# A change to a kernel

A Trainium2 kernel in raw Bass. Each change is traced through the code before it is run; then its result is given, and at the end why.

## The inputs

From the reference program:

~~~python
D_MODEL = 1024
BATCH = 1
SEQ = 1024
DEPTH = 1
CHUNK = 64
CONV_WIDTH = D_MODEL
CONV_GROUPS = 16
CONV_K = 3
LRU_WIDTH = D_MODEL
LRU_HEADS = 16
LRU_HEAD_DIM = LRU_WIDTH // LRU_HEADS
LRU_CONV_K = 4
LRU_C = 8.0
D_FF = ((-(-8 * D_MODEL // 3)) + 255) // 256 * 256
RMS_EPS = 1e-6
IN_WIDTHS = (CONV_WIDTH, CONV_WIDTH, CONV_WIDTH, LRU_WIDTH, LRU_WIDTH, D_MODEL, D_MODEL)
IN_TOTAL = sum(IN_WIDTHS)
SPLIT_POINTS = tuple(int(v) for v in np.cumsum(IN_WIDTHS)[:-1])
D_MIX = 2 * D_MODEL
SSD_WIDTH = D_MIX // 2
SSD_HEAD_DIM = 64
SSD_HEADS = SSD_WIDTH // SSD_HEAD_DIM
SSD_GROUPS = 2
SSD_STATE = 128
SSD_CONV = 4
SSD_XBC = SSD_WIDTH + 2 * SSD_GROUPS * SSD_STATE
ML_WIDTH = D_MIX - SSD_WIDTH
ML_HEADS = 8
ML_HEAD_DIM = ML_WIDTH // ML_HEADS
ML_CONV = 4
IN_COLS = (SSD_WIDTH + SSD_XBC + SSD_HEADS) + (4 * ML_WIDTH + 2 * ML_HEADS)
MOE_GROUPS = 4
EXPERTS_PER_GROUP = 8
N_EXPERTS = MOE_GROUPS * EXPERTS_PER_GROUP
TOP_K = 2
D_EXPERT = D_MODEL // 2
EPS = 1e-6
def setup_inputs(seed=0):
    out = dict(first_inputs(seed))
    for name, value in second_inputs(seed + 1).items():
        if name != "x":
            out[name + "_2"] = value
    return out
def setup_inputs(seed=0):
    import zlib
    import numpy as np
    out = dict(_drawn_inputs(seed))
    spreads = {}
    factors = {'lru_ba': 8.0,
     'lru_bx': 6.587,
     'gate_bias': 4.955,
     'ml_conv_b_2': 4.792,
     'ml_i_bias_2': 64.0,
     'ml_norm_w_2': 3.8,
     'router_g_b_2': 11.458,
     'router_e_b_2': 12.808,
     'norm_f_w_2': 8.193,
     'ssd_conv_b_2': 3.663,
     'ssd_norm_w_2': 4.361,
     'norm2_w_2': 3.383}
    for name, (base, spread) in spreads.items():
        noise = np.random.default_rng([zlib.crc32(name.encode()), seed]).standard_normal(out[name].shape)
        drawn = base * np.exp(spread * noise) if base else spread * noise
        out[name] = __import__('jax').numpy.asarray(drawn.astype(out[name].dtype))
    for name, factor in factors.items():
        out[name] = (out[name] * factor).astype(out[name].dtype)
    return out
~~~

## The kernel

This version passes the check below. Parts that the changes do not touch are left out, as marked.

~~~python
from contextlib import ExitStack
import concourse.bass as bass
from concourse import mybir
F32 = mybir.dt.float32
F32R = mybir.dt.float32r
I32 = mybir.dt.int32
U32 = mybir.dt.uint32
ACT = mybir.ActivationFunctionType
ALU = mybir.AluOpType
AX = mybir.AxisListType.X
P = 128
EPS = 1e-6
# ... lines 13 to 25 left out
    def __init__(self, eng, sem, per=0):
        self.eng, self.sem, self.per, self.base, self.n = eng, sem, per, 0, 0
# ... lines 28 to 34 left out
    def link(self, ins):
        self.inc(ins)
        self.wait()
# ... lines 38 to 48 left out
    def sem(self, name):
        s = self.nc.alloc_semaphore(name)
        USED.append(s)
        return s
# ... lines 53 to 57 left out
    def take(self, name, shape, dt=F32):
        n = 4
        for s in shape[1:]:
            n *= s
        t = self.nc.alloc_sbuf_tensor_at(name, shape, dt, offset=self.at)
        self.at += -(-n // 32) * 32
        assert self.at <= self.end, name
        return t
# ... lines 66 to 68 left out
def f32(ap):
    return ap.bitcast(F32)
# ... lines 71 to 87 left out
def norm_parts(nc, c, tag, x_tm, gain_row, out_hl, x_dram=None, x_out=None, row_gain=None, rows_out=None, x_ready=None,
# ... lines 89 to 115 left out
    s_hi = c.sem(f"{tag}_high")
    s_lo = c.sem(f"{tag}_low")
# ... lines 118 to 211 left out
    def low(dve, t):
        dve.wait_ge(s_hi, t + 1)
        nc.vector.tensor_tensor(out_hl[:, 1, :, t * P:(t + 1) * P], big.xg[:, t % 2],
                                f32(out_hl[:, 0, :, t * P:(t + 1) * P]), ALU.subtract).then_inc(s_lo, 1)
# ... lines 216 to 231 left out
        loads, _, on_pool, (_, measure), scale, high, (_, invert), gained, low, turn = norm_parts(
            nc, c, tag, x_tm, gain_row, out_hl, x_dram)
        block = ctx.enter_context(nc.Block(no_gpsimd_drain=True))
        @block.sync
        def _(sp):
            loads(sp)
            for j in range(first.N):
                sp.dma_start(first.stage[:, j], first.w_v[:, :, first.order[j], 0, :]).then_inc(first.loaded[j], 16)
        @block.gpsimd
        def _(pool):
            on_pool(pool)
        @block.scalar
        def _(act):
            def w_high(j):
                act.wait_ge(first.loaded[j], 16)
                nc.scalar.activation(first.w_hl[j][:, 0], first.stage[:, j], ACT.Copy).then_inc(first.s_hi, 1)
            for t in range(tiles):
                measure(act, t)
                if t >= 1:
                    scale(act, t - 1)
                if t >= 2:
                    high(act, t - 2)
            scale(act, tiles - 1)
            high(act, tiles - 2)
            w_high(0)
            high(act, tiles - 1)
            w_high(1)
# ... lines 259 to 276 left out
        def _(pe):
            for t in range(tiles):
                turn(pe, t)
def mm3(nc, out, w_hl, x_hl, first, last):
    nc.tensor.matmul(out, w_hl[0], x_hl[0], start=first, stop=False)
    nc.tensor.matmul(out, w_hl[0], x_hl[1], start=False, stop=False)
    return nc.tensor.matmul(out, w_hl[1], x_hl[0], start=False, stop=last)
# ... lines 284 to 288 left out
    first.stage = c.sb("m1_stage", [P, 3, KT, P])
    first.w_hl = [c.sb(f"m1_w_hl{s}", [P, 2, KT, P], F32R) for s in range(3)]
    first.w_v = A.w_in[0].rearrange("(k p) (j f m) -> p k j f m", p=P, m=P, f=FT)
    first.loaded = c.sems("m1_w_loaded", 3)
    first.s_hi, first.s_lo = c.sem("m1_w_high"), c.sem("m1_w_low")
# ... lines 294 to 298 left out
    nxt.stage = c.sb("mg_stage", [P, 2, KT, P])
    nxt.w_hl = [c.sb(f"mg_w_hl{s}", [P, 2, KT, P], F32R) for s in range(2)]
# ... lines 301 to 305 left out
def first_mixers(nc, A, h_hl, scr, first, nxt):
    S, D = A.x.shape[1], A.x.shape[2]
    KT, FT, HALF = D // P, D // P, S // 2
# ... lines 309 to 316 left out
    with ExitStack() as ctx:
        c = Core(nc, ctx)
        stage, w_hl, w_v = first.stage, first.w_hl, first.w_v
# ... lines 320 to 341 left out
        loaded, s_hi, s_lo, s_mm = first.loaded, first.s_hi, first.s_lo, c.sem("m1_products")
# ... lines 343 to 353 left out
        block = ctx.enter_context(nc.Block(no_gpsimd_drain=True))
# ... lines 355 to 578 left out
    nxt.stage = room.take("wo_stage", [P, nxt.NS, w_v.shape[2] // 2])
    nxt.s_w = c.sems("wo_w_loaded", nxt.NS)
    return nxt
def merge_mixers(nc, A, scr, hl, pre, nxt):
    S, D = A.x.shape[1], A.x.shape[2]
    KT, HALF = D // P, S // 2
    with ExitStack() as ctx:
# ... lines 586 to 590 left out
        stage, w_hl, w_v = pre.stage, pre.w_hl, pre.w_v
# ... lines 592 to 596 left out
        block = ctx.enter_context(nc.Block(no_gpsimd_drain=True))
# ... lines 598 to 601 left out
        def _(sp):
            for what, n in order + sum(later, []):
                if n < (2 if what == "w" else NY):
                    continue
                if what == "w":
                    q, m = divmod(n, KT)
                    wait(sp, s_wl, n - 1)
                    sp.dma_start(stage[:, n % 2], w_v[q][:, :, m, :]).then_inc(w_in[n % 2], 16)
                else:
                    wait(sp, s_yl, n - NY + 1)
                    sp.dma_start(ystage[:, n % NY], (scr.ya if n < KT else scr.yb)[n % KT]).then_inc(y_in[n % NY], 16)
            sp.wait_ge(s_yl, 2 * KT)
            for n in range(nxt.NS):
                h, k = divmod(n, KT)
                sp.dma_start(nxt.stage[:, n], nxt.w_v[:, k, h * HALF:(h + 1) * HALF]).then_inc(nxt.s_w[n], 16)
        @block.gpsimd
        def _(pool):
            for n in range(2 * KT):
                wait(pool, s_read, min(n - 1, KT))
                wait(pool, s_sum, n - 1 - KT)
                pool.dma_start(sg[:, n % 2], (scr.sga if n < KT else scr.sgb)[n % KT]).then_inc(g_in[n % 2], 16)
# ... lines 623 to 648 left out
        def _(dve):
            v = nc.vector
            def low(what, n):
                if what == "w":
                    if n < 2:
                        return
                    dve.wait_ge(s_wh, n + 1)
                    v.tensor_tensor(w_hl[n % 2][:, 1], stage[:, n % 2], f32(w_hl[n % 2][:, 0]), ALU.subtract).then_inc(s_wl, 1)
                else:
                    dst, k = ysplit[n]
                    dve.wait_ge(s_yh, n + 1)
                    v.tensor_tensor(dst[:, 1, k], ystage[:, n % NY], f32(dst[:, 0, k]), ALU.subtract).then_inc(s_yl, 1)
# ... lines 661 to 685 left out
        def _(pe):
            for t in range(2 * KT):
                pe.wait_ge(s_wl, t + 1)
                wait(pe, s_read, t - 1)
                x_hl = hl if t < KT else yb_hl
                for k in range(KT):
                    if t % KT == 0:
                        pe.wait_ge(s_yl, (t // KT) * KT + k + 1)
                    for h in range(2):
                        last = mm3(nc, ps[t % 2][:, h], (w_hl[t % 2][:, 0, k], w_hl[t % 2][:, 1, k]),
                                   (x_hl[:, 0, k, h * HALF:(h + 1) * HALF], x_hl[:, 1, k, h * HALF:(h + 1) * HALF]),
                                   k == 0, k == KT - 1)
                last.then_inc(s_mm, 1)
def add_product(nc, tag, x_tm, hl, pre, x_dram, norm, ahead=None):
    tiles, D = x_tm.shape[1], x_tm.shape[2]
    HALF, K = D // 2, hl.shape[2]
    NB, NS, w_v = 4, pre.NS, pre.w_v
    with ExitStack() as ctx:
        c = Core(nc, ctx)
        stage = pre.stage
        at_w = nc.sbuf_base
        w_hl = [c.sb(f"{tag}_w_hl{h}", [P, 2, K, HALF], F32R) for h in range(2)]
# ... lines 708 to 718 left out
        s_hi, s_lo, s_mm, s_add = c.sem(f"{tag}_w_high"), c.sem(f"{tag}_w_low"), c.sem(f"{tag}_products"), c.sem(f"{tag}_added")
# ... lines 720 to 723 left out
        block = ctx.enter_context(nc.Block(no_gpsimd_drain=True))
        @block.sync
        def _(sp):
            for n in range(NS, 2 * K):
                h, k = divmod(n, K)
                wait(sp, s_lo, n - NS + 1)
                sp.dma_start(stage[:, n % NS], w_v[:, k, h * HALF:(h + 1) * HALF]).then_inc(s_w[n % NS], 16)
            for t in range(tiles):
                sp.dma_start(x_tm[:, t], x_dram[t * P:(t + 1) * P, :]).then_inc(s_x[t], 16)
            if norm is not None:
                loads(sp)
                stores(sp)
            if ahead is not None:
                sp.wait_ge(s_mm, 2 * tiles - 1)
                for n in range(2):
                    sp.dma_start(raw[n][:], ahead.w_v[n][:, :, 0, :]).then_inc(ahead.w_in[n], 16)
# ... lines 740 to 746 left out
        def _(pool):
            if norm is not None:
                on_pool(pool)
        @block.scalar
        def _(act):
            for n in range(2 * K):
                h, k = divmod(n, K)
                act.wait_ge(s_w[n % NS], 16 * (n // NS + 1))
                nc.scalar.activation(w_hl[h][:, 0, k], stage[:, n % NS], ACT.Copy).then_inc(s_hi, 1)
# ... lines 756 to 767 left out
        def _(dve):
            for n in range(2 * K):
                h, k = divmod(n, K)
                dve.wait_ge(s_hi, n + 1)
                nc.vector.tensor_tensor(w_hl[h][:, 1, k], stage[:, n % NS], f32(w_hl[h][:, 0, k]), ALU.subtract).then_inc(s_lo, 1)
# ... lines 773 to 792 left out
        def _(pe):
            for t in range(tiles):
                tok = slice(t * P, (t + 1) * P)
# ... lines 796 to 808 left out
def first_weights(nc, c, A, at):
# ... lines 810 to 812 left out
    pre.s_hi, pre.s_lo = c.sems("ff_w_high", 3), c.sems("ff_w_low", 3)
# ... lines 814 to 816 left out
def row_weights(nc, c, A):
# ... lines 818 to 821 left out
    rows.stage = c.ctx.enter_context(nc.sbuf_tensor("pj_stage", [P, rows.NS, half], F32, side="right"))
    rows.s_w = c.sems("pj_w_loaded", rows.NS)
    return rows
def feed_forward(nc, A, x_tm, hl, pre, s_add, tail, rows, done):
    tiles, D = x_tm.shape[1], x_tm.shape[2]
    S = tiles * P
    KT, HALF = D // P, 512
# ... lines 829 to 832 left out
    with ExitStack() as ctx:
# ... lines 834 to 844 left out
        w_in, s_hi, s_lo = pre.w_in, pre.s_hi, pre.s_lo
# ... lines 846 to 848 left out
        block = ctx.enter_context(nc.Block(no_gpsimd_drain=True))
# ... lines 850 to 853 left out
        def _(sp):
            def step(i):
                for b in range(2):
                    f = 2 * i + b
                    for n in range(2):
                        if f:
                            wait(sp, s_lo[n], f)
                            sp.dma_start(stage2[n], w_v[n][:, :, f, :]).then_inc(w_in[n], 16)
                    wait(sp, s_lo[2], f)
                    sp.dma_start(st[:, 2], wd_v[:, f, :]).then_inc(w_in[2], 16)
            for i in range(NF // 2):
                step(i)
            norm_loads(sp)
            for n in range(rows.NS):
                sp.dma_start(rows.stage[:, n], rows.w[0][:, n]).then_inc(rows.s_w[n], 16)
        @block.gpsimd
        def _(pool):
            norm_pool(pool)
            retire_semaphores(nc, done)
        @block.scalar
        def _(act):
            def high(n, f, b):
# ... lines 876 to 880 left out
                if n < 2:
                    nc.scalar.activation(wg_hl[n][b][:, 0], stage2[n], ACT.Copy).then_inc(s_hi[n], 1)
                else:
                    nc.scalar.activation(wd_hl[b][:, 0], st[:, 2], ACT.Copy).then_inc(s_hi[2], 1)
# ... lines 885 to 905 left out
        def _(dve):
            v = nc.vector
            def low(n, f, b):
                dve.wait_ge(s_hi[n], f + 1)
                if n < 2:
                    v.tensor_tensor(wg_hl[n][b][:, 1], stage2[n], f32(wg_hl[n][b][:, 0]), ALU.subtract).then_inc(s_lo[n], 1)
                else:
                    v.tensor_tensor(wd_hl[b][:, 1], st[:, 2], f32(wd_hl[b][:, 0]), ALU.subtract).then_inc(s_lo[2], 1)
# ... lines 914 to 928 left out
            def step(i, last=False):
                for b in range(2):
# ... lines 931 to 943 left out
                    v.tensor_tensor(a_hl[b][:, 1], act_f[:], f32(a_hl[b][:, 0]), ALU.subtract).then_inc(s_al, 1)
# ... lines 945 to 948 left out
        def _(pe):
            def down(f, b):
                pe.wait_ge(s_al, f + 1)
                pe.wait_ge(s_lo[2], f + 1)
                for g in range(ND):
                    t, h = divmod(g, 2)
                    tok = slice(t * P, (t + 1) * P)
# ... lines 956 to 974 left out
            def down_two(f):
                pe.wait_ge(s_lo[2], f + 2)
                pe.wait_ge(s_al, f + 2)
                for g in range(ND):
                    t, h = divmod(g, 2)
                    tok = slice(t * P, (t + 1) * P)
# ... lines 981 to 989 left out
def narrow_rows(nc, ps, w_hl, hl):
    KT, HALF = hl.shape[2], ps.shape[2]
# ... lines 992 to 1002 left out
def projections(nc, A, x_tm, at, hl, scr, parts, late, EARLY, rows):
    KT, S = hl.shape[2], hl.shape[3]
    T, D, HALF = S // P, KT * P, 512
    NB, NS, NH = 4, 4, 4
# ... lines 1007 to 1014 left out
    row_w, stage, s_w = rows.w, rows.stage, rows.s_w
    NXB, NQK, NO = 12, 2 * HM, HM
    NCV, NCOL = NXB + NQK, NXB + NQK + NO
    K = 4
# ... lines 1019 to 1024 left out
    with ExitStack() as ctx:
        c = Core(nc, ctx)
        (_, stores, _, (measure_first, measure), scale, high, (norm_x, invert), gained, low, turn) = parts
# ... lines 1028 to 1033 left out
        w_hl = [c.sb(f"pj_w_hl{h}", [P, 2, KT, HALF], F32R) for h in range(2)]
        gone = Over(nc, at_w, nc.sbuf_base)
        s_ost = c.sems("pj_out_stored", NB)
        s_hi, s_lo, s_mm, s_out = c.sem("pj_w_high"), c.sem("pj_w_low"), c.sem("pj_products"), c.sem("pj_out_ready")
# ... lines 1038 to 1071 left out
        block = ctx.enter_context(nc.Block(no_gpsimd_drain=True))
# ... lines 1073 to 1154 left out
        def _(act):
            def w_high(n):
# ... lines 1157 to 1162 left out
                nc.scalar.activation(w_dst(h)[:, 0, k], stage[:, n % NS], ACT.Copy).then_inc(s_hi, 1)
# ... lines 1164 to 1242 left out
        def _(dve):
            v, ch = nc.vector, Chain(dve, s_ch)
            conv = Chain(dve, c_dv, K - 1)
            def w_low(n):
                h, k = divmod(n, KT)
                dve.wait_ge(s_hi, n + 1)
                v.tensor_tensor(w_dst(h)[:, 1, k], stage[:, n % NS], f32(w_dst(h)[:, 0, k]), ALU.subtract).then_inc(s_lo, 1)
            def c_low(f):
                b = f % 2
                dve.wait_ge(c_hi, f + 1)
                v.tensor_tensor(cw_hl[b][:, 1], cstage[:, b], f32(cw_hl[b][:, 0]), ALU.subtract).then_inc(c_lo, 1)
# ... lines 1254 to 1311 left out
            v.tensor_tensor(g_hl[:, 1], gstage[:], f32(g_hl[:, 0]), ALU.subtract).then_inc(s_gl, 1)
# ... lines 1313 to 1348 left out
        def _(pe):
            def product(g):
                h, t = divmod(g, T)
                tok = slice(t * P, (t + 1) * P)
# ... lines 1353 to 1417 left out
def ssd_chunks(nc, A, x_tm, at_hl, w2, scr, done):
    NC, H, G, W = scr.T, SSD_HEADS, SSD_GROUPS, 1024
    HG, HD, XT = H // G, W // H, W // P
    GW, HALF = W // G, 512
    with ExitStack() as ctx:
        c = Core(nc, ctx)
        old = Over(nc, at_hl, at_hl + 16 * W * 4)
        upper, ident, ones, after = (c.sb(f"sd_{n}", [P, P]) for n in ("upper", "ident", "ones", "after"))
# ... lines 1426 to 1451 left out
        block = ctx.enter_context(nc.Block(no_gpsimd_drain=True))
# ... lines 1453 to 1567 left out
        def _(dve):
# ... lines 1569 to 1581 left out
            def matrices(k, g):
                dve.wait_ge(a_l, G * k + g + 1)
                m = lt[:, k % 2, g * HG:(g + 1) * HG]
                v.tensor_tensor(m, m, cbm[:, g].unsqueeze(1).to_broadcast([P, HG, P]), ALU.mult).then_inc(d_m, 1)
# ... lines 1586 to 1598 left out
            for k in range(NC):
# ... lines 1600 to 1643 left out
                v.tensor_tensor(yh[:, 1], yt[:], f32(yh[:, 0]), ALU.subtract).then_inc(d_yl, 1)
# ... lines 1645 to 1654 left out
            def take(n):
                if n >= 2:
                    pe.wait_ge(*readers[n - 2])
# ... lines 1658 to 1726 left out
def mlstm_chunks(nc, A, x_tm, hl, scr, done):
    NC, H, D = scr.T, ML_HEADS, P
# ... lines 1729 to 1732 left out
    NJ, QH, HALF, NS = len(TRIPLES), 4, 512, 4
    NE, NGR = A.router_e_w_2.shape[2], A.router_g_w_2.shape[2]
    NL = NE + NGR
    with ExitStack() as ctx:
# ... lines 1737 to 1751 left out
        xn, hrow, stage = later[:, 0], later[:, 1], later[:].rearrange("p a (b n) -> p (a b) n", n=HALF)
# ... lines 1753 to 1771 left out
        (d_cs, d_st6, d_var, d_st, d_ch, d_sc, d_p, d_kw, d_q, d_y, d_yl, d_add, d_lg) = (
            c.sem(f"ml_dve_{n}") for n in ("carry", "stats", "var", "state", "chain", "scale", "p", "kw", "q", "y", "low", "added",
                                           "logits"))
        (n_rs, n_xg, n_lo) = (c.sem(f"n4_{n}") for n in ("rstd_ready", "gained", "low"))
        (g_w, g_st, g_hr) = (c.sem(f"ml_pool_{n}") for n in ("w", "state", "h_rows"))
        block = ctx.enter_context(nc.Block(no_gpsimd_drain=True))
# ... lines 1778 to 1829 left out
        def _(pool):
# ... lines 1831 to 1843 left out
            def causal(k):
# ... lines 1845 to 1847 left out
                nc.gpsimd.tensor_tensor(w[:, b], rows_g[:, b], neg[:].unsqueeze(1).to_broadcast([P, H, P]), ALU.add).then_inc(g_w, 1)
# ... lines 1849 to 1859 left out
            for n in range(KT, NW):
                k = n - KT
                pool.wait_ge(s_whi, n + 1)
                nc.gpsimd.tensor_tensor(hl[:, 1, k, HALF:], stage[:, n % NS], f32(hl[:, 0, k, HALF:]), ALU.subtract).then_inc(s_wlp, 1)
# ... lines 1864 to 1941 left out
        def _(dve):
# ... lines 1943 to 1950 left out
            def variances(k):
# ... lines 1952 to 1958 left out
                ch.inc(v.tensor_tensor(sm[:, DIF], st6[:, :, 1], st6[:, :, 4], ALU.subtract))
# ... lines 1960 to 2000 left out
            def w_low(n):
                h, k = divmod(n, KT)
                cut = slice(h * HALF, (h + 1) * HALF)
                dve.wait_ge(s_whi, n + 1)
                v.tensor_tensor(hl[:, 1, k, cut], stage[:, n % NS], f32(hl[:, 0, k, cut]), ALU.subtract).then_inc(s_wlo, 1)
# ... lines 2006 to 2016 left out
            def gained(t):
# ... lines 2018 to 2022 left out
                v.tensor_tensor(hh[:, 1], xg[:], f32(hh[:, 0]), ALU.subtract).then_inc(n_lo, 1)
# ... lines 2024 to 2031 left out
            def y_low(k):
                dve.wait_ge(a_yh, k + 1)
                v.tensor_tensor(yh[:, 1], yt[:], f32(yh[:, 0]), ALU.subtract).then_inc(d_yl, 1)
# ... lines 2035 to 2043 left out
            for k in range(NC + 3):
# ... lines 2045 to 2063 left out
                if k == 0:
                    dve.wait_ge(s_rhi, 1)
                    v.tensor_tensor(r_hl[:, :, 1], r_st[:], f32(r_hl[:, :, 0]), ALU.subtract).then_inc(s_rlo, 1)
# ... lines 2067 to 2088 left out
            def take(n):
                if n >= 2:
                    pe.wait_ge(*readers[n - 2])
                return n
# ... lines 2093 to 2184 left out
def route(nc, A, hl, scr, c, block, mem):
    T, KT = scr.T, hl.shape[2]
    NE, NGR = A.router_e_w_2.shape[2], A.router_g_w_2.shape[2]
    EG, NL = NE // NGR, NE + NGR
    NT, NX = scr.NT, scr.NX
    MOST = T - 1
    before, ones, ident = c.sb("rt_before", [P, P]), c.sb("rt_ones", [P, P]), mem.ident
    io_i, tok_i = c.sb("rt_iota_i", [P, P], I32), c.sb("rt_token_i", [P, T], I32)
    io, tok = c.sb("rt_iota", [P, P]), c.sb("rt_token", [P, 2, T])
    iom = c.sb("rt_iota_m", [P, NE])
    room = Room(mem.late)
    gl, el = scr.gl[:], scr.el[:]
    ge, gh, gpen, cand4 = (room.take([T, NGR]) for n in range(4))
    el2, cand, oh1, oh2, o, tmp = (room.take([T, NE]) for n in range(6))
    oc = room.take([T + 1, NE])
    s8 = room.take([8, T])
    n_e, nx, xb, xe, dd, one32 = (room.take([NE]) for n in range(6))
    ina, inb = room.take([NX + 1, NE]), room.take([NX + 1, NE])
    more = room.take([NX + 1])
    pair, src, NOWHERE = room.take([NT]), room.take([NT]), float(8 * T * P)
    idx, rank, ddp, jr, q, tl = (room.take([2, T]) for n in range(6))
    in_tile = room.take([T, 2, NT])
    in_slot = mem.xg[:].rearrange("p b (j n) -> p (b j) n", n=P)
    ps_r = mem.ps_a[:, 0:2].rearrange("p a n -> p (a n)").rearrange("p (t n) -> p t n", t=T)
    ps_n, ps_list = mem.ps_x[:, 0, 0:NE], mem.ps_g[:, 0:NT]
    s_id0 = c.sem("rt_ident_steps")
    s_c, s_c0, s_cf = c.sem("rt_consts"), c.sem("rt_const_steps"), c.sem("rt_const_copies")
    s_ch, s_e, s_o, s_rank, s_hot = c.sem("rt_chain"), c.sem("rt_exp"), c.sem("rt_counts_ready"), c.sem("rt_ranked"), c.sem("rt_pair_hot")
    s_e2, s_listed = c.sem("rt_exp_done"), c.sem("rt_listed")
    mem.s_list, mem.s_routed = c.sem("rt_list_ready"), c.sem("rt_routed")
    @block.gpsimd
    def _(pool):
        nc.gpsimd.iota(io_i[:], pattern=[[1, P]], base=0, channel_multiplier=0).then_inc(s_c, 1)
        nc.gpsimd.iota(tok_i[:], pattern=[[P, T]], base=0, channel_multiplier=1).then_inc(s_c, 1)
        identity(nc, pool, mem.s_id, s_id0, ident[:], 0)
        nc.gpsimd.memset(before[:], 1.0).then_inc(s_c0, 1)
        nc.gpsimd.memset(ones[:], 1.0).then_inc(s_c, 1)
        pool.wait_ge(s_c0, 1)
        nc.gpsimd.affine_select(out=before[:], in_=before[:], compare_op=ALU.is_gt, fill=0.0, base=0, pattern=[[1, P]],
                                channel_multiplier=-1).then_inc(s_c, 1)
    @block.vector
    def _(dve):
        v = nc.vector
        dve.wait_ge(s_c, 2)
        v.tensor_copy(io[:], io_i[:]).then_inc(s_cf, 1)
        v.tensor_copy(tok[:, 0], tok_i[:]).then_inc(s_cf, 1)
        dve.wait_ge(s_cf, 2)
        v.tensor_scalar(tok[:, 1], tok[:, 0], float(T * P + 1), None, ALU.add).then_inc(s_cf, 1)
        dve.wait_ge(s_cf, 3)
        v.tensor_scalar(tok[:, 0], tok[:, 0], 1.0, None, ALU.add).then_inc(s_cf, 1)
        v.tensor_scalar(iom[:], io[:, 0:NE], -64.0, None, ALU.add).then_inc(s_cf, 1)
        v.memset(one32, 1.0).then_inc(s_cf, 1)
        v.memset(nx, 0.0).then_inc(s_cf, 1)
        v.memset(jr, 0.0).then_inc(s_cf, 1)
        v.memset(oc[:, 0], 0.0).then_inc(s_cf, 1)
    def chosen():
        @block.scalar
        def _(act):
            act.wait_ge(s_e, 1)
            nc.scalar.activation(ge, ge, ACT.Exp).then_inc(s_e2, 1)
            act.wait_ge(s_e, 2)
            nc.scalar.activation(s8[:, 4], s8[:, 4], ACT.Exp).then_inc(s_e2, 1)
        @block.tensor
        def _(pe):
            pe.wait_ge(s_c, 4)
            pe.wait_ge(s_o, 1)
            nc.tensor.matmul(ps_n, ones[:], oc[:, T], start=True, stop=True).then_inc(s_rank, 1)
            nc.tensor.matmul(ps_r, before[:], o, start=True, stop=False)
            nc.tensor.matmul(ps_r, ones[:], oc[:, 0:T], start=False, stop=True).then_inc(s_rank, 1)
            for j in range(2 * T):
                pe.wait_ge(s_hot, 2 * j + 2)
                last = nc.tensor.matmul(ps_list, in_slot[:, j], in_tile[:, j // 2, j % 2], start=j == 0, stop=j == 2 * T - 1)
            last.then_inc(s_listed, 1)
        @block.vector
        def _(dve):
            v, ch = nc.vector, Chain(dve, s_ch)
            wide = lambda ap, n: ap.unsqueeze(2).to_broadcast([P, T, n])
            rows = lambda ap: ap.unsqueeze(1).to_broadcast([P, T, ap.shape[1]])
            def first_of(vals, top, n, scratch, at, hot):
                ch.link(v.tensor_reduce(top, vals, AX, ALU.max))
                ch.link(v.tensor_tensor(scratch, vals, wide(top, n), ALU.is_equal))
                ch.link(v.scalar_tensor_tensor(scratch, scratch, -64.0, rows(io[:, 0:n]), ALU.mult, ALU.add))
                ch.link(v.tensor_reduce(at, scratch, AX, ALU.min))
                ch.link(v.tensor_tensor(hot, rows(iom[:, 0:n]), wide(at, n), ALU.is_equal))
            dve.wait_ge(s_cf, 9)
            first_of(gl, s8[:, 0], NGR, cand4, s8[:, 1], gh)
            v.tensor_tensor(ge, gl, wide(s8[:, 0], NGR), ALU.subtract).then_inc(s_e, 1)
            per_group = lambda ap: ap.rearrange("p t g -> p (t g)").unsqueeze(2).to_broadcast([P, T * NGR, EG])
            groups = lambda ap: ap.rearrange("p t (g e) -> p (t g) e", e=EG)
            ch.inc(v.tensor_scalar(gpen, gh, -1.0, 1e30, ALU.add, ALU.mult))
            ch.link(v.tensor_tensor(groups(el), groups(el), per_group(gh), ALU.mult))
            ch.link(v.tensor_tensor(groups(el), groups(el), per_group(gpen), ALU.add))
            first_of(el, s8[:, 2], NE, cand, idx[:, 0], oh1)
            ch.link(v.scalar_tensor_tensor(el2, oh1, -2e30, el, ALU.mult, ALU.add))
            first_of(el2, s8[:, 3], NE, cand, idx[:, 1], oh2)
            v.tensor_tensor(s8[:, 4], s8[:, 3], s8[:, 2], ALU.subtract).then_inc(s_e, 1)
            ch.link(v.tensor_tensor(o, oh1, oh2, ALU.add))
            for t in range(T):
                ins = v.tensor_tensor(oc[:, t + 1], oc[:, t], o[:, t], ALU.add)
                if t + 1 < T:
                    ch.link(ins)
                else:
                    ins.then_inc(s_o, 1)
            dve.wait_ge(s_rank, 1)
            ch.link(v.tensor_copy(n_e, ps_n))
            for m in range(1, MOST + 1):
                ch.link(v.scalar_tensor_tensor(nx, n_e, float(P * m), nx, ALU.is_gt, ALU.add))
            ch.link(v.tensor_tensor_scan(xe, one32, nx, 0.0, ALU.mult, ALU.add))
            ch.link(v.tensor_tensor(xb, xe, nx, ALU.subtract))
            ch.link(v.scalar_tensor_tensor(dd, xb, float(NE - 1), io[:, 0:NE], ALU.add, ALU.subtract))
            dve.wait_ge(s_rank, 2)
            for n, hot in enumerate((oh1, oh2)):
                ch.link(v.tensor_tensor(tmp, hot, ps_r, ALU.mult))
                ch.link(v.tensor_reduce(rank[:, n], tmp, AX, ALU.add))
                ch.link(v.tensor_tensor(tmp, hot, rows(dd), ALU.mult))
                ch.link(v.tensor_reduce(ddp[:, n], tmp, AX, ALU.add))
            for m in range(1, MOST + 1):
                ch.link(v.scalar_tensor_tensor(jr, rank, float(P * m), jr, ALU.is_ge, ALU.add))
            ch.inc(v.scalar_tensor_tensor(q, jr, -float(P), rank, ALU.mult, ALU.add))
            ch.link(v.tensor_tensor(ddp, jr, ddp, ALU.add))
            ch.link(v.scalar_tensor_tensor(tl, jr, 0.0, ddp, ALU.is_gt, ALU.mult))
            ch.link(v.scalar_tensor_tensor(tl, idx, 64.0, tl, ALU.add, ALU.add))
            for j in range(2 * T):
                t, n = divmod(j, 2)
                v.tensor_scalar(in_slot[:, j], io[:], q[:, n, t:t + 1], None, ALU.is_equal).then_inc(s_hot, 1)
                v.tensor_scalar(in_tile[:, t, n], io[:, 0:NT], tl[:, n, t:t + 1], tok[:, n, t:t + 1], ALU.is_equal, ALU.mult).then_inc(s_hot, 1)
            dve.wait_ge(s_listed, 1)
            ch.link(v.tensor_scalar(pair, ps_list, 0.0, NOWHERE, ALU.is_equal, ALU.mult))
            ch.link(v.scalar_tensor_tensor(pair, ps_list, -1.0, pair, ALU.add, ALU.add))
            ch.link(v.tensor_scalar(src, pair, float(T * P), -float(T * P), ALU.is_ge, ALU.mult))
            ch.link(v.tensor_tensor(src, src, pair, ALU.add))
            v.tensor_copy(scr.lst[:], src).then_inc(mem.s_list, 1)
            ch.inc(v.tensor_copy(scr.row[:], pair))
            dve.wait_ge(s_e2, 2)
            ch.link(v.tensor_reduce(s8[:, 5], ge, AX, ALU.add))
# ... lines 2320 to 2324 left out
            over = lambda ap: ap.unsqueeze(1).to_broadcast([P, NX + 1, NE])
            jw = io[:, 0:NX + 1].unsqueeze(2).to_broadcast([P, NX + 1, NE])
            ch.inc(v.tensor_tensor(ina, jw, over(xb), ALU.is_ge))
            ch.link(v.tensor_tensor(inb, jw, over(xe), ALU.is_lt))
            ch.link(v.tensor_tensor(ina, ina, inb, ALU.mult))
            ch.link(v.tensor_tensor(ina, ina, over(io[:, 0:NE]), ALU.mult))
            ch.link(v.tensor_reduce(more, ina, AX, ALU.add))
# ... lines 2332 to 2342 left out
    def take(self, shape):
        n = 1
        for s in shape:
            n *= s
        ap = self.ap[:, self.at:self.at + n]
        self.at += n
        assert self.at <= self.ap.shape[1]
        if len(shape) == 1:
            return ap
        if len(shape) == 2:
            return ap.rearrange("p (a b) -> p a b", b=shape[1])
        return ap.rearrange("p (a b c) -> p a b c", b=shape[1], c=shape[2])
def expert_memory(c, A, hl):
    NE, D, F = A.exp_w_gate_2.shape[1:]
    KT, FT, NU, NS = D // P, F // P, 12, 6
    mem = Names()
    mem.stage = c.sb("ex_stage", [P, NS, D])
    old = hl[:].rearrange("p a k s -> p (a k s)")
    mem.w_hl = [c.sb(f"ex_w_hl{u}", [P, 2, D], F32R)[:] for u in range(4)]
    mem.w_hl += [old[:, 2 * D * u:2 * D * (u + 1)].rearrange("p (a n) -> p a n", a=2) for u in range(NU - 4)]
# ... lines 2363 to 2366 left out
    mem.ys = c.sb("ex_ys", [P, 2, D])
# ... lines 2368 to 2374 left out
def experts(nc, A, scr, c, block, mem):
    NE, D, F = A.exp_w_gate_2.shape[1:]
    KT, FT, NU, NS = D // P, F // P, 12, 6
    PAIRS = 2 * scr.T * P
    assert NE % 2 == 0 and F == 512 and D == 1024
    stage, w_hl, xg, xs_hl = mem.stage, mem.w_hl, mem.xg, mem.xs_hl
    silu, act_f, a_hl, ys, ident = mem.silu, mem.act_f, mem.a_hl, mem.ys, mem.ident
    ps_g, ps_u, ps_a, ps_d, ps_x = mem.ps_g, mem.ps_u, mem.ps_a, mem.ps_d, mem.ps_x
    s_w, s_row, s_st = c.sems("ex_w_loaded", NS), c.sems("ex_rows_gathered", 2), c.sems("ex_ys_stored", 2)
    s_hi, s_lo, s_use = c.sem("ex_w_high"), c.sem("ex_w_low"), c.sem("ex_w_used")
# ... lines 2385 to 2396 left out
    slot = lambda e, u: number(e, u) % NS if isinstance(e, int) else (u - 4) % NS
# ... lines 2398 to 2403 left out
    def high(act, e, u):
        s = slot(e, u)
        act.wait_ge(s_w[s], loads(e, u))
        wait(act, s_use, used_before(e, u))
        nc.scalar.activation(w_hl[u][:, 0], stage[:, s], ACT.Copy).then_inc(s_hi, 1)
    def low(dve, e, u):
        dve.wait_ge(s_hi, number(e, u) + 1)
        nc.vector.tensor_tensor(w_hl[u][:, 1], stage[:, slot(e, u)], f32(w_hl[u][:, 0]), ALU.subtract).then_inc(s_lo, 1)
    def ahead():
        @block.sync
        def _(sp):
            for at, u in in_order:
                e = at - 1 if u >= 8 else at
                n = number(e, u)
                wait(sp, s_lo, n - NS + 1)
                dst = stage[:, n % NS]
                sp.dma_start(dst if u >= 8 else dst.rearrange("p (k n) -> p k n", n=F), weight_unit(A, u, e)).then_inc(s_w[n % NS], 16)
        @block.scalar
        def _(act):
            for u in range(8):
                high(act, 0, u)
        @block.vector
        def _(dve):
            for u in range(4):
                low(dve, 0, u)
    def main():
        @block.gpsimd
        def _(pool):
            def store(e):
                pool.wait_ge(s_ys, e + 1)
                pool.indirect_dma_start(out=scr.ys, out_offset=bass.IndirectOffsetOnAxis(ap=scr.row[:, e:e + 1], axis=0),
                                        in_=ys[:, e % 2], in_offset=None, bounds_check=PAIRS - 1,
                                        oob_is_err=False).then_inc(s_st[e % 2], 16)
            pool.wait_ge(mem.s_list, 1)
            for e in range(NE):
                wait(pool, s_xt, e - 1)
                pool.indirect_dma_start(out=xg[:, e % 2], out_offset=None, in_=scr.h,
                                        in_offset=bass.IndirectOffsetOnAxis(ap=scr.lst[:, e:e + 1], axis=0),
                                        bounds_check=PAIRS // 2 - 1, oob_is_err=False).then_inc(s_row[e % 2], 16)
                if e == 0:
                    pool.wait_ge(mem.s_routed, 1)
                if e >= 4:
                    store(e - 4)
            for e in range(NE - 4, NE):
                store(e)
            for b in range(2):
                pool.wait_ge(s_st[b], 16 * (NE // 2))
        @block.scalar
        def _(act):
# ... lines 2453 to 2493 left out
            def rows_out(e, b):
# ... lines 2495 to 2499 left out
                nc.scalar.activation(ys[:, b], ps_d[:], ACT.Copy).then_inc(s_ys, 1)
# ... lines 2501 to 2505 left out
        def _(dve):
            v = nc.vector
            def x_low(e, b):
                dve.wait_ge(s_xh, e + 1)
                v.tensor_tensor(xs_hl[b][:, 1], ps_x[:], f32(xs_hl[b][:, 0]), ALU.subtract).then_inc(s_xl, 1)
            def step(i, last=False):
                for b in range(2):
                    e = 2 * i + b
                    if isinstance(e, int) and e == 0:
                        for u in range(4, 8):
                            low(dve, 0, u)
                        x_low(0, 0)
                    end, first = last and b == 1, isinstance(e, int) and e == 0
                    for u in range(0 if not end else 4, 4):
                        if u == 2 and not first:
                            act_low(e - 1)
                        low(dve, e + 1, u)
                    if end:
                        act_low(e - 1)
                    else:
                        x_low(e + 1, 1 - b)
                        for u in range(4, 8):
                            low(dve, e + 1, u)
# ... lines 2529 to 2532 left out
                    for u in range(8, 12):
                        low(dve, e, u)
            def act_low(e):
                dve.wait_ge(s_ah, e + 1)
                v.tensor_tensor(a_hl[:, 1], ps_a[:], f32(a_hl[:, 0]), ALU.subtract).then_inc(s_al, 1)
# ... lines 2538 to 2541 left out
        def _(pe):
# ... lines 2543 to 2548 left out
            def hidden(e, b, ps, u0):
                for u in range(u0, u0 + 4):
                    pe.wait_ge(s_lo, number(e, u) + 1)
                    for kk in range(2):
                        k = 2 * (u - u0) + kk
                        last = mm3(nc, ps[:], (xs_hl[b][:, 0, k], xs_hl[b][:, 1, k]),
                                   (w_hl[u][:, 0, kk * F:(kk + 1) * F], w_hl[u][:, 1, kk * F:(kk + 1) * F]),
                                   k == 0, k == KT - 1)
                    last.then_inc(s_use, 1)
            def down(e):
                wait(pe, s_ys, e)
                pe.wait_ge(s_al, e + 1)
                for u in range(8, 12):
                    k = u - 8
                    pe.wait_ge(s_lo, number(e, u) + 1)
                    for h in range(2):
                        cols = slice(h * 512, (h + 1) * 512)
                        last = mm3(nc, ps_d[:, cols], (a_hl[:, 0, k], a_hl[:, 1, k]), (w_hl[u][:, 0, cols], w_hl[u][:, 1, cols]),
# ... lines 2567 to 2593 left out
def further_tiles(nc, A, scr):
    NE, D, F = A.exp_w_gate_2.shape[1:]
    KT, FT, NX = D // P, F // P, scr.NX
    PAIRS = 2 * scr.T * P
    with ExitStack() as ctx:
        c = Core(nc, ctx)
        stage = c.sb("fx_stage", [P, 4, D])
        w_hl = c.sb("fx_w_hl", [P, 2, 4, D], F32R)
# ... lines 2602 to 2605 left out
        ys = c.sb("fx_ys", [P, D])
# ... lines 2607 to 2609 left out
        s_w, s_hi, s_lo, s_use = c.sem("fx_w_loaded"), c.sem("fx_w_high"), c.sem("fx_w_low"), c.sem("fx_w_used")
# ... lines 2611 to 2614 left out
        block = ctx.enter_context(nc.Block(no_gpsimd_drain=True))
# ... lines 2616 to 2622 left out
        def _(pool):
            identity(nc, pool, s_id, s_id0, ident[:], 0)
            nc.gpsimd.memset(xg[:], 0.0).then_inc(s_zero, 1)
            pool.wait_ge(s_zero, 1)
            n = pool.value_load(count, min_val=0, max_val=NX)
            for j in range(NX):
                with pool.If(n > j):
                    wait(pool, s_xt, j)
                    pool.indirect_dma_start(out=xg[:], out_offset=None, in_=scr.h,
                                            in_offset=bass.IndirectOffsetOnAxis(ap=scr.lst[:, NE + j:NE + j + 1], axis=0),
                                            bounds_check=PAIRS // 2 - 1, oob_is_err=False).then_inc(s_row, 16)
                    pool.wait_ge(s_ys, j + 1)
                    pool.indirect_dma_start(out=scr.ys, in_=ys[:], in_offset=None,
                                            out_offset=bass.IndirectOffsetOnAxis(ap=scr.row[:, NE + j:NE + j + 1], axis=0),
                                            bounds_check=PAIRS - 1, oob_is_err=False).then_inc(s_st, 16)
        @block.scalar
        def _(act):
            def body(j):
                e = act.value_load(scr.more[0:1, bass.ds(j, 1)], min_val=0, max_val=NE - 1)
                for r in range(3):
# ... lines 2643 to 2652 left out
                    nc.scalar.activation(w_hl[:, 0], stage[:], ACT.Copy).then_inc(s_hi, 1)
# ... lines 2654 to 2658 left out
                nc.scalar.activation(ys[:], ps_d[:], ACT.Copy).then_inc(s_ys, 1)
# ... lines 2660 to 2662 left out
        def _(dve):
            v = nc.vector
            dve.sem_inc(s_lo, 1)
            def body(j):
                def low(r):
                    dve.wait_ge(s_hi, 3 * j + r + 1)
                    v.tensor_tensor(w_hl[:, 1], stage[:], f32(w_hl[:, 0]), ALU.subtract).then_inc(s_lo, 1)
                low(0)
                dve.wait_ge(s_xh, j + 1)
                v.tensor_tensor(xs_hl[:, 1], ps_x[:], f32(xs_hl[:, 0]), ALU.subtract).then_inc(s_xl, 1)
                low(1)
# ... lines 2674 to 2676 left out
                low(2)
                dve.wait_ge(s_ah, j + 1)
                v.tensor_tensor(a_hl[:, 1], ps_a[:], f32(a_hl[:, 0]), ALU.subtract).then_inc(s_al, 1)
            for_tiles(dve, body)
        @block.tensor
        def _(pe):
            pe.sem_inc(s_use, 1)
            pe.wait_ge(s_id, 1)
            def body(j):
# ... lines 2686 to 2690 left out
                for r, ps in enumerate((ps_g, ps_u)):
                    pe.wait_ge(s_lo, 3 * j + r + 2)
                    for k in range(KT):
                        w = w_hl[:, :, k // 2, (k % 2) * F:(k % 2 + 1) * F]
# ... lines 2695 to 2702 left out
                for k in range(FT):
                    for h in range(2):
                        cols = slice(h * 512, (h + 1) * 512)
                        last = mm3(nc, ps_d[:, cols], (a_hl[:, 0, k], a_hl[:, 1, k]), (w_hl[:, 0, k, cols], w_hl[:, 1, k, cols]),
# ... lines 2707 to 2709 left out
def combine(nc, A, scr, x_tm, out):
    T, D, NB = scr.T, A.x.shape[2], 4
    with ExitStack() as ctx:
# ... lines 2713 to 2721 left out
        block = ctx.enter_context(nc.Block(no_gpsimd_drain=True))
        @block.sync
        def _(sp):
            sp.dma_start(rowg[:], A.norm_f_w_2.rearrange("(a n) -> a n", a=1).broadcast_to([P, D])).then_inc(s_g, 16)
            def rows(t):
                wait(sp, s_x, t - NB + 1)
                sp.dma_start(y[:, t % NB], scr.ys.rearrange("(n t p) d -> t p n d", n=2, p=P)[t]).then_inc(s_y[t % NB], 16)
            for t in range(NB):
                rows(t)
            for t in range(T):
                if t + NB < T:
                    rows(t + NB)
                sp.wait_ge(s_res, t + 1)
                sp.dma_start(out[t * P:(t + 1) * P, :], res[:, t % 2]).then_inc(s_st[t % 2], 16)
            for b in range(2):
                sp.wait_ge(s_st[b], 16 * (T // 2))
        @block.gpsimd
        def _(pool):
            nc.gpsimd.memset(eps[:], EPS).then_inc(s_eps, 1)
        @block.scalar
        def _(act):
            act.wait_ge(s_eps, 1)
            for t in range(T):
                act.wait_ge(s_x, t + 1)
                nc.scalar.activation(square[:], x_tm[:, t], ACT.Square, accum_out=ssq[:, 0, t:t + 1]).then_inc(s_sq, 1)
                act.wait_ge(s_sq, t + 1)
                nc.scalar.activation(ssq[:, 1, t:t + 1], ssq[:, 0, t:t + 1], ACT.Sqrt, scale=1.0 / D, bias=eps[:]).then_inc(s_std, 1)
# ... lines 2749 to 2772 left out
        block = ctx.enter_context(nc.Block(no_gpsimd_drain=True))
# ... lines 2774 to 2778 left out
def scratch(nc, ctx, A):
    S, D, NE = A.x.shape[1], A.x.shape[2], A.router_e_w_2.shape[2]
    T, KT = S // P, D // P
    scr = Names()
    scr.T, scr.NX = T, 2 * T - 1
    scr.NT = NE + 2 * T
# ... lines 2785 to 2794 left out
    scr.ys = dram("ys", [2 * S, D])
    scr.gate = ctx.enter_context(nc.sbuf_tensor("pair_gates", [P, 2, T], F32))
    scr.row = ctx.enter_context(nc.sbuf_tensor("pair_rows", [P, scr.NT], U32))
    scr.lst = ctx.enter_context(nc.sbuf_tensor("expert_rows", [P, scr.NT], U32))
    scr.more = ctx.enter_context(nc.sbuf_tensor("further_tiles", [P, scr.NX + 1], I32))
    return scr
def program(nc, A, out):
    T, KT = A.x.shape[1] // P, A.x.shape[2] // P
    with ExitStack() as ctx:
# ... lines 2804 to 2811 left out
        room = lambda: Over(nc, nc.sbuf_top, nc.sbuf_top + 3 * KT * P * 4)
# ... lines 2813 to 2870 left out
~~~

## The check

Each version is built for the chip and then run in the instruction-level simulator with its race detector on. The run must end, and the outputs must be finite and agree with the reference within bounds. A version can fail by a data race, a semaphore race, a deadlock, NaN or inf, wrong values, a read of memory that it has not written, or a refusal by the build. The simulator fills memory that was never written with NaN and refuses most reads of bytes that still belong to an earlier tile.

## Change 1, to the kernel above

~~~diff
--- before.py
+++ after.py
@@ -2432,7 +2432,7 @@
             def store(e):
                 pool.wait_ge(s_ys, e + 1)
                 pool.indirect_dma_start(out=scr.ys, out_offset=bass.IndirectOffsetOnAxis(ap=scr.row[:, e:e + 1], axis=0),
-                                        in_=ys[:, e % 2], in_offset=None, bounds_check=PAIRS - 1,
+                                        in_=ys[:, e % 2], in_offset=None, bounds_check=PAIRS - 1, compute_op=ALU.add,
                                         oob_is_err=False).then_inc(s_st[e % 2], 16)
             pool.wait_ge(mem.s_list, 1)
             for e in range(NE):
~~~

### Trace

1. The diff has one hunk, in `store(e)` of the `main()` pool block in `experts`. It adds `compute_op=ALU.add` to the indirect DMA from `ys[:, e % 2]` (SBUF, [128, 1024] fp32) to `scr.ys` (DRAM, [2*S, D] = [2048, 1024]). Rows come from `scr.row[:, e:e + 1]`, and the semaphore is still `s_st[e % 2]` by 16. No wait, index, shape or slot changes. The scatter in `further_tiles` is untouched.

2. Is the operand legal for its engine? The DMA is issued on `pool`, the software path. The Trainium skill's DMA page ties per-element accumulate to GpSimd, and it names an indirect scatter with accumulate-add as a form that runs. `ys` is made by `c.sb("ex_ys", [P, 2, D])`, and neither side of the transfer is in PSUM. The dtype argument of `dram(...)` is in left-out lines, but the same pair of tensors was already copied by this queue. No printed line gives a build refusal.

3. Do two partitions or two experts name one row? `in_tile[:, t, n]` places `tok[:, n]` in the list. `tok[:, 0]` is token + 1, and `tok[:, 1]` is token + T*P + 1, with T*P = 1024. After `scr.row = list - 1`, the first choices have rows 0..1023 and the second choices 1024..2047. Every (token, choice) pair has its own row, and one slot of one tile.
An empty slot has list value 0, so `pair` becomes `NOWHERE` - 1 = 8*1024 - 1 = 8191. That is above `bounds_check=PAIRS - 1` = 2047, and `oob_is_err=False` skips it. Thus no row repeats inside a DMA or between experts, and no addend is lost to a duplicate.

4. Does the new read of the destination race with other stores? Trip e=4 issues `store(0)` after `s_ys` ≥ 1; trip e=5 issues `store(1)` after `s_ys` ≥ 2; a middle trip e=18 issues `store(14)`; the last loop issues 28..31. Nothing on `pool` waits for `store(0)` to land before `store(1)`, and queue order would not supply that. By step 3 the touched rows are disjoint, so no bytes are shared between the read-modify-writes of two experts. A detector that took all of `scr.ys` as the range would already have met the write against write pairs of the version that passes. That rests on the actual rows, and leaves a smaller doubt about how a read against a write is recorded.

5. Semaphores: each parity of `s_st` receives 16 stores of 16, and the tail waits `16 * (NE // 2)` = 256 on each. The counts are unaltered, so the ends of the waits are as before and no cycle is introduced. Reuse of `ys[:, e % 2]` is governed by waits in the left-out `rows_out` lines, which the hunk does not touch.

6. What value does the add read? The accumulate reads row r of `scr.ys`, adds `ys`, and writes it back. Who writes row r earlier? `scr.ys = dram("ys", [2 * S, D])` only allocates. The printed writers are `store(e)` itself and the scatter of `further_tiles`, whose tiles hold other pairs (those past the first 128 of an expert). No printed memset or DMA clears `scr.ys`, and the plain copy that preceded needed no cleared buffer. Since each row is named once, its first read by the add is of bytes never written.

7. Following the value: the simulator holds NaN there. For expert 0, any slot with a routed pair produces NaN + y = NaN in that row. Every pair in the first 128 rows of its expert takes this path, which covers at least most of the 2048 pairs; only overflow pairs are written plainly. `combine` then loads `scr.ys.rearrange("(n t p) d -> t p n d", ...)` into `y`, for the residual rows and norm, so NaN reaches that load. Could a gate of zero hide it? NaN times any gate remains NaN.

8. Which symptom is first? The hazard is an accumulate over uninitialised DRAM, certain on every schedule. The addresses are valid and in bounds, and the filled NaN is what the add leaves in `scr.ys`. A report as an unwritten read is the nearest alternative; a race report between accumulating scatters comes next. The forecast is that NaN turns up in `scr.ys`.

Verdict before the run: it produces NaN or inf (chance of passing: 4 in 100).

### Result

The version produced NaN or inf.

~~~text
NonfiniteError: scratch_ys has 262144 nan elements, 100%
~~~

## Trying a fix

Steps 6 and 7 found it. The `scratch_ys` count, 262144, equals 128 * 2 * 1024, one `combine` load; 100% means none escaped. `scr.ys` needs zeros landed before `store(0)`. `before`, free once `mem.s_list` rises, can supply them without new SBUF, ahead of the first gather.

~~~diff
--- before.py
+++ after.py
@@ -2213,4 +2213,5 @@
     s_e2, s_listed = c.sem("rt_exp_done"), c.sem("rt_listed")
     mem.s_list, mem.s_routed = c.sem("rt_list_ready"), c.sem("rt_routed")
+    mem.zero, mem.s_zero = before, s_c0
     @block.gpsimd
     def _(pool):
@@ -2382,4 +2383,5 @@
     ps_g, ps_u, ps_a, ps_d, ps_x = mem.ps_g, mem.ps_u, mem.ps_a, mem.ps_d, mem.ps_x
     s_w, s_row, s_st = c.sems("ex_w_loaded", NS), c.sems("ex_rows_gathered", 2), c.sems("ex_ys_stored", 2)
+    s_clear = c.sem("ex_ys_cleared")
     s_hi, s_lo, s_use = c.sem("ex_w_high"), c.sem("ex_w_low"), c.sem("ex_w_used")
     s_xt, s_xh, s_xl = c.sem("ex_rows_turned"), c.sem("ex_x_high"), c.sem("ex_x_low")
@@ -2436,4 +2438,10 @@
                                         oob_is_err=False).then_inc(s_st[e % 2], 16)
             pool.wait_ge(mem.s_list, 1)
+            nc.gpsimd.memset(mem.zero[:], 0.0).then_inc(mem.s_zero, 1)
+            pool.wait_ge(mem.s_zero, 2)
+            clear = scr.ys.rearrange("(b p) (g n) -> b p g n", p=P, n=P)
+            for b in range(PAIRS // P):
+                pool.dma_start(clear[b], mem.zero[:].unsqueeze(1).to_broadcast([P, D // P, P])).then_inc(s_clear, 16)
+            pool.wait_ge(s_clear, 16 * (PAIRS // P))
             for e in range(NE):
                 wait(pool, s_xt, e - 1)
~~~

All 2048 rows hold zeros before any accumulate reads them. `mem.s_list` follows `s_rank` at 2, so the matmul has finished reading `before`; `s_c0` goes from 1 to 2, and 16 clears make 256. Remaining risks are one more semaphore, the pool queue's descriptor room with 16 broadcast copies, and how the detector treats accumulating scatters in flight together. They leave a good but not certain chance. Chance of passing: 77 in 100.

The patched version passed the check.

The pass confirms that clearing `scr.ys` before the first add cures the fault with the accumulate kept; the patched version was not run on a chip. That `before` is free rested partly on left-out lines of `route`, and the tie to a `combine` load stays an inference. The 100% speaks only of the 262144 elements counted, an eighth of the 2097152 in `scr.ys`, so it does not show that no row elsewhere escaped. The wait stands ahead of the first gather; the add itself needs it only before `store(0)`.

## Why change 1 failed

The Trainium skill's DMA page says that an accumulate reads its destination and writes it later, so each destination row needs contents beforehand; the NaN fill comes from the check. Before the change `store(e)` was a plain copy, which overwrote each row it named and did not read the old bytes.

On a chip the add would take whatever earlier bytes the scratch held, so the result would be wrong unless they were zero; not run.

The trace in hindsight. The forecast was right. Steps 6 and 7 decided it and hold as far as the NaN in `scr.ys`; step 7's "at least most" of the pairs rests on the routing, which is not printed, and the message does not show NaN at `out`. Recounted: `NOWHERE` is 8192, so an empty slot gives 8191, above 2047; each parity has 16 stores, 256 in all; the last loop stores 28 to 31. Steps 2 and 5 leaned in part on left-out lines (the dtype of `dram`, the waits in `rows_out`). Step 4's remark on how a detector takes ranges is a guess, but the patched version keeps the accumulating scatters and passed without a race report. The first result settles step 8's doubt: NaN was reported, neither an unwritten read nor a race.

To carry over. When a plain store becomes an accumulating DMA, find the line that writes every row it adds to, and the wait that lets that write land before the first add to the row; a buffer that was only ever overwritten may have neither.
